# A change to a kernel

A Trainium2 kernel in raw Bass. Each change is traced through the code before it is run; then its result is given, and at the end why.

## The inputs

From the reference program:

~~~python
D_MODEL = 1024
BATCH = 1
SEQ = 2048
DEPTH = 1
D_MIX = D_MODEL
HG_WIDTH = D_MIX // 2
HG_HEAD_DIM = 128
HG_HEADS = HG_WIDTH // HG_HEAD_DIM
HG_CHUNK = 64
SW_WIDTH = D_MIX - HG_WIDTH
SW_HEAD_DIM = 64
SW_Q_HEADS = SW_WIDTH // SW_HEAD_DIM
SW_KV_HEADS = SW_Q_HEADS // 4
SW_KV_WIDTH = SW_KV_HEADS * SW_HEAD_DIM
WINDOW = 128
ROPE_THETA = 500000.0
ROPE_DIM = SW_HEAD_DIM // 4
DN_ALPHA = (2.0 * DEPTH) ** 0.25
DN_BETA = (8.0 * DEPTH) ** -0.25
LN_EPS = 1e-5
RMS_EPS = 1e-6
IN_SIZES = (HG_WIDTH, HG_WIDTH, HG_WIDTH, HG_WIDTH, SW_WIDTH, SW_KV_WIDTH, SW_KV_WIDTH, SW_WIDTH)
IN_WIDTH = sum(IN_SIZES)
IN_SPLITS = tuple(int(s) for s in np.cumsum(IN_SIZES)[:-1])
_first_inputs = first_inputs
_narrow_inputs = first_inputs
HEAD_DIM = 64
D_MIX_2 = D_MODEL
D_RWKV = D_MIX_2 // 2
D_FOX = D_MIX_2 - D_RWKV
H_RWKV = D_RWKV // HEAD_DIM
H_FOX = D_FOX // HEAD_DIM
DECAY_LORA = 64
AAA_LORA = 64
Q_BLOCK = 128
NORM_EPS = 1e-6
GN_EPS = 64e-5
GATE_COLS = D_MIX_2
def setup_inputs(seed=0):
    out = dict(first_inputs(seed))
    for name, value in second_inputs(seed + 1).items():
        if name != "x":
            out[name + "_2"] = value
    for name, value in third_inputs(seed + 2).items():
        if name != "x":
            out[name + "_3"] = value
    return out
def setup_inputs(seed=0):
    import zlib
    import numpy as np
    out = dict(_drawn_inputs(seed))
    spreads = {}
    factors = {}
    for name, (base, spread) in spreads.items():
        noise = np.random.default_rng([zlib.crc32(name.encode()), seed]).standard_normal(out[name].shape)
        drawn = base * np.exp(spread * noise) if base else spread * noise
        out[name] = __import__('jax').numpy.asarray(drawn.astype(out[name].dtype))
    for name, factor in factors.items():
        out[name] = (out[name] * factor).astype(out[name].dtype)
    return out
~~~

## The kernel

This version passes the check below. Parts that the changes do not touch are left out, as marked.

~~~python
import math
from contextlib import ExitStack
import concourse.bass as bass
import numpy as np
from concourse import mybir
F32 = mybir.dt.float32
BF16 = mybir.dt.bfloat16
F32R = mybir.dt.float32r
ALU = mybir.AluOpType
ACT = mybir.ActivationFunctionType
AX = mybir.AxisListType.X
P = 128
D = 1024
KC = D // P
SEQ = 2048
TILES = SEQ // P
BANK = 512
# ... lines 18 to 31 left out
class Stage:
    def __init__(self, nc, ctx, name):
        self.nc, self.ctx, self.name, self.sems = nc, ctx, name, []
    def sb(self, name, shape, dt=F32):
        return self.ctx.enter_context(self.nc.sbuf_tensor(f"{self.name}_{name}", shape, dt))
    def bank(self, name):
        return self.ctx.enter_context(self.nc.psum_tensor(f"{self.name}_{name}", [P, BANK], F32))
# ... lines 39 to 110 left out
class Parts:
    def __init__(self, s, name, shape):
        self.high, self.low = s.sb(f"{name}_high", shape, F32R), s.sb(f"{name}_low", shape, F32R)
    def take_low(self, dve, part, whole):
        return dve.tensor_tensor(part(self.low), whole, part(self.high).bitcast(F32), ALU.subtract)
class SplitWeights(Parts):
    def __init__(self, s, cols):
        shape = [P, KC, cols[-1][1]]
        self.high = s.sb("w_high", shape, F32R)
        with s.nc.sbuf_tensor(f"{s.name}_w_loaded", shape, F32) as loaded:
            self.loaded = loaded
        self.low = s.sb("w_low", shape, F32R)
        self.cols = cols
        self.here, self.high_ready, self.low_ready = ([s.sem(f"{n}{c}") for c in range(len(cols))] for n in ("w_here", "w_high", "w_low"))
    def load(self, sp, w_in, c, pieces):
        load_columns(sp, self.loaded, w_in, pieces, self.here[c])
    def take_high_of(self, act, c, transfers):
        lo, hi = self.cols[c]
        act.wait_ge(self.here[c], 16 * transfers)
        act.copy(self.high[:, :, lo:hi], self.loaded[:, :, lo:hi]).then_inc(self.high_ready[c], 1)
    def take_low_of(self, dve, c):
        lo, hi = self.cols[c]
        dve.wait_ge(self.high_ready[c], 1)
        self.take_low(dve, lambda ap: ap[:, :, lo:hi], self.loaded[:, :, lo:hi]).then_inc(self.low_ready[c], 1)
    def project(self, pe, out, hT, c, low_here, lo=None, hi=None):
        if lo is None:
            lo, hi = self.cols[c]
        for kc in range(KC):
            pe.matmul(out, hT.high[:, kc, :], self.high[:, kc, lo:hi], start=kc == 0, stop=False)
            pe.matmul(out, hT.high[:, kc, :], self.low[:, kc, lo:hi], start=False, stop=False)
        low_here()
        for kc in range(KC):
            last = pe.matmul(out, hT.low[:, kc, :], self.high[:, kc, lo:hi], start=False, stop=kc == KC - 1)
        return last
def shift_rows(sp, dst, src, n, here):
    whole = (P - n) // 16 * 16
    sp.dma_start(dst[n:n + whole, :], src[0:whole, :]).then_inc(here, 16)
    sp.dma_start(dst[n + whole:P, :], src[whole:P - n, :]).then_inc(here, 16)
def rows_of(eng, t):
    return bass.ds(t * P if isinstance(t, int) else eng.snap(t * P), P)
HG = 512
HG_HEADS = 4
CHUNK = 64
def hgrn(nc, x, w_in, lb_logits, hg_norm_w, masks, mixed):
    with ExitStack() as ctx:
        s = Stage(nc, ctx, "hg")
        sb, sem = s.sb, s.sem
        w = SplitWeights(s, [(c * HG, (c + 1) * HG) for c in range(4)])
        ident = sb("ident", [P, P])
        upto = sb("upto", [P, P])
        after = sb("after", [P, P])
        halves = sb("halves", [P, 2])
        span = sb("span", [P, HG])
        centre = sb("centre", [P, HG])
        half_norm = sb("half_norm", [P, HG])
        power = sb("power", [P, HG_HEADS])
        xt = [sb(f"xt{p}", [P, D]) for p in range(2)]
        hT = Parts(s, "hT", [P, KC, P])
        tanh = sb("tanh", [P, HG])
        q2 = [sb(f"q2{p}", [P, HG]) for p in range(2)]
        tanh_f = [sb(f"tanh_f{p}", [P, HG]) for p in range(2)]
        v = [sb(f"v{p}", [P, HG]) for p in range(2)]
        gate2 = [sb(f"gate2{p}", [P, HG]) for p in range(2)]
        part = sb("part", [P, HG])
        f = sb("f", [P, HG])
        k = sb("k", [P, HG])
        logf = sb("logf", [P, HG])
        e_cum = sb("e_cum", [P, HG])
        e_neg = sb("e_neg", [P, HG])
        e_rest = sb("e_rest", [P, HG])
        decay = sb("decay", [P, HG_HEADS, 2])
        qd = sb("qd", [P, HG])
        kd = sb("kd", [P, HG])
        ks = sb("ks", [P, HG])
        qdT = sb("qdT", [P, HG_HEADS, P])
        kdT = sb("kdT", [P, HG_HEADS, P])
        A = sb("A", [P, HG_HEADS, P])
# ... lines 188 to 194 stand in the diff
        pj = [s.bank(f"pj{b}") for b in range(2)]
        cum_a = s.bank("cum_a")
        rest_o = s.bank("rest_o")
        tot_i0 = s.bank("tot_i0")
        inc1 = s.bank("inc1")
        tq = s.bank("tq")
        tk = s.bank("tk")
        consts_in, low_ready = sem("consts_in"), sem("low_ready")
        x_here = [sem(f"x_here{p}") for p in range(2)]
        stored = [sem(f"stored{p}") for p in range(2)]
        set_up, set_up_act, set_up_pool = sem("set_up"), sem("set_up_act"), sem("set_up_pool")
        x_turned, hT_ready = sem("x_turned"), sem("hT_ready")
        chunk_ready, tanh_ready = sem("chunk_ready"), sem("tanh_ready")
        taken = [sem(f"taken{c}") for c in range(4)]
        f_ready, logf_ready, cum_ready, exp_ready = sem("f_ready"), sem("logf_ready"), sem("cum_ready"), sem("exp_ready")
        dec_ready, ks_ready, turned_ready = sem("dec_ready"), sem("ks_ready"), sem("turned_ready")
        qdT_ready, kdT_ready, A_done, A_ready = sem("qdT_ready"), sem("kdT_ready"), sem("A_done"), sem("A_ready")
        inc_ready, S_mid, S_end, o_done, o_ready = sem("inc_ready"), sem("S_mid"), sem("S_end"), sem("o_done"), sem("o_ready")
        ms_ready, rstd_ready, mix_ready = sem("ms_ready"), sem("rstd_ready"), sem("mix_ready")
        block = s.block()
        @block.sync
        def _(sp):
            for dst, src in ((ident[:], masks["ident"]), (upto[:], masks["chunk_upto"]), (after[:], masks["chunk_after"]),
                             (halves[:], masks["halves"]), (logits[0], row(lb_logits, 0, HG)),
                             (logits[1], lb_logits[1:2, :].to_broadcast([P, HG])),
                             (half_norm[:], row(hg_norm_w, 0, HG))):
                sp.dma_start(dst, src).then_inc(consts_in, 16)
            sp.dma_start(xt[0][:], x[0:P, :]).then_inc(x_here[0], 16)
            for c in range(4):
                w.load(sp, w_in, c, [(c * HG, c * HG, HG)])
            def step(i, hi, pi, t, ht, pt):
                if i is not None and not (isinstance(i, int) and i == TILES - 1):
                    need(sp, x_turned, 2 * i)
                    sp.dma_start(xt[1 - pi][:], x[bass.ds((i + 1) * P, P), :]).then_inc(x_here[1 - pi], 16)
                if t is not None:
                    sp.wait_ge(mix_ready, t + 1)
                    sp.dma_start(mixed[bass.ds(t * P, P), 0:HG], mix[pt][:]).then_inc(stored[pt], 16)
            pipeline(sp, step)
            for p in range(2):
                sp.wait_ge(stored[p], 16 * TILES // 2)
        @block.tensor
        def _(pe):
            pe.wait_ge(consts_in, 16 * 7)
            def turn_x(i, hi, pi):
                pe.wait_ge(x_here[pi], 16 * (hi + 1))
                need(pe, low_ready, 2 * i)
                for g in range(2):
                    for c in range(4):
                        last = pe.transpose((tq, tk)[g][:, c * P:(c + 1) * P], xt[pi][:, (4 * g + c) * P:(4 * g + c + 1) * P], ident[:])
                    last.then_inc(x_turned, 1)
            def project(i, c):
                if c == 0:
                    pe.wait_ge(hT_ready, 2 * i + 2)
                if c < 2:
                    need(pe, taken[c + 2], i)
                else:
                    pe.wait_ge(taken[c - 2], i + 1)
                if isinstance(i, int) and i == 0:
                    pe.wait_ge(w.low_ready[c], 1)
                last = w.project(pe, pj[c % 2][:], hT, c, lambda: c == 0 and pe.wait_ge(low_ready, 2 * i + 2))
                last.then_inc(chunk_ready, 1)
            def cumulate(t):
                pe.wait_ge(logf_ready, t + 1)
                need(pe, o_ready, t)
                pe.matmul(cum_a[:], upto[:], logf[:], start=True, stop=True)
                pe.matmul(rest_o[:], after[:], logf[:], start=True, stop=True)
                need(pe, S_end, t)
                for h in range(HG_HEADS):
                    last = pe.matmul(tot_i0[:, 2 * h:2 * h + 2], logf[:, h * P:(h + 1) * P], halves[:], start=True, stop=True)
# ... lines 264 to 269 left out
                    last = pe.transpose(tk[:, h * P:(h + 1) * P], kd[:, h * P:(h + 1) * P], ident[:])
                last.then_inc(turned_ready, 1)
            def attend(t):
                pe.wait_ge(qdT_ready, t + 1)
                pe.wait_ge(kdT_ready, t + 1)
                for h in range(HG_HEADS):
                    last = pe.matmul(cum_a[:, h * P:(h + 1) * P], kdT[:, h, :], qdT[:, h, :], start=True, stop=True)
                last.then_inc(A_done, 1)
            def increments(t, pt):
                pe.wait_ge(ks_ready, t + 1)
                for c, bank in ((0, tot_i0), (1, inc1)):
                    lo = c * CHUNK
                    for h in range(HG_HEADS):
                        last = pe.matmul(bank[:, h * P:(h + 1) * P], ks[lo:lo + CHUNK, h * P:(h + 1) * P],
                                         v[pt][lo:lo + CHUNK, h * P:(h + 1) * P], start=True, stop=True)
                    last.then_inc(inc_ready, 1)
            def outputs(t, pt):
                pe.wait_ge(A_ready, t + 1)
                need(pe, S_end, t)
                pe.wait_ge(S_mid, t + 1)
                for h in range(HG_HEADS):
                    cols = slice(h * P, (h + 1) * P)
                    for c in range(2):
                        lo = c * CHUNK
                        pe.matmul(rest_o[lo:lo + CHUNK, cols], qdT[:, h, lo:lo + CHUNK], S[c][:, h, :], start=True, stop=False)
                    last = pe.matmul(rest_o[:, cols], A[:, h, :], v[pt][:, cols], start=False, stop=True)
                last.then_inc(o_done, 1)
            def step(i, hi, pi, t, ht, pt):
                if i is not None:
                    turn_x(i, hi, pi)
                if t is not None:
                    cumulate(t)
                if i is not None:
                    project(i, 0)
                if t is not None:
                    turn_qk(t)
                if i is not None:
                    project(i, 1)
                if t is not None:
                    attend(t)
                    increments(t, pt)
                if i is not None:
                    project(i, 2)
                if t is not None:
                    outputs(t, pt)
                if i is not None:
                    project(i, 3)
            pipeline(pe, step)
        @block.scalar
        def _(act):
            act.wait_ge(set_up_pool, 1)
            act.activation(span[:], part[:], ACT.Tanh, scale=0.5).then_inc(set_up_act, 1)
            w.take_high_of(act, 0, 1)
            def take_x(i):
                for g in range(2):
                    act.wait_ge(x_turned, 2 * i + g + 1)
                    act.copy(hT.high[:, 4 * g:4 * g + 4, :], heads((tq, tk)[g][:], 4)).then_inc(hT_ready, 1)
            def take(i, pi, c):
                if isinstance(i, int) and i == 0 and c < 3:
                    w.take_high_of(act, c + 1, 1)
                act.wait_ge(chunk_ready, 4 * i + c + 1)
                if c in (0, 3):
                    if c == 0:
                        need(act, taken[3], i)
                    else:
                        act.wait_ge(taken[0], i + 1)
                    act.activation(tanh[:], pj[c % 2][:], ACT.Tanh, scale=0.5).then_inc(tanh_ready, 1)
                elif c == 1:
                    act.activation(tanh_f[pi][:], pj[1][:], ACT.Tanh, scale=0.5).then_inc(taken[1], 1)
# ... lines 339 to 347 stand in the diff
                    act.wait_ge(cum_ready, t + 1)
                    act.activation(e_cum[:], cum_a[:], ACT.Exp)
                    act.activation(e_neg[:], cum_a[:], ACT.Exp, scale=-1.0)
                    act.activation(e_rest[:], rest_o[:], ACT.Exp)
                    act.activation(decay[:].rearrange("p h c -> p (h c)"), tot_i0[:, 0:8], ACT.Exp).then_inc(exp_ready, 1)
                if i is not None:
                    take(i, pi, 0)
                if t is not None:
                    act.wait_ge(turned_ready, t + 1)
                    act.copy(qdT[:], heads(tq[:], 4)).then_inc(qdT_ready, 1)
                if i is not None:
                    take(i, pi, 1)
                    take(i, pi, 2)
                if t is not None:
# ... lines 362 to 367 stand in the diff
        def _(pool):
            pool.memset(power[:], -0.5)
            pool.memset(S[0][:], 0.0)
            pool.wait_ge(consts_in, 16 * 7)
            pool.tensor_tensor(part[:], logits[0], logits[1], ALU.subtract).then_inc(set_up_pool, 1)
            pool.drain()
            def step(i, hi, pi, t, ht, pt):
                if t is not None:
                    pool.wait_ge(ms_ready, t + 1)
                    pool.tensor_tensor(rstd[:], ms[:], power[:], ALU.pow).then_inc(rstd_ready, 1)
            pipeline(pool, step)
        @block.vector
        def _(dve):
            dve.wait_ge(consts_in, 16 * 7)
            dve.wait_ge(set_up_act, 1)
            dve.tensor_scalar(centre[:], span[:], 0.25, 0.75, ALU.mult, ALU.add)
            dve.tensor_scalar(half_norm[:], half_norm[:], 0.5, None, ALU.mult)
            dve.drain()
            dve.tensor_scalar(span[:], span[:], -0.25, 0.25, ALU.mult, ALU.add).then_inc(set_up, 1)
            dve.drain()
            w.take_low_of(dve, 0)
            def take_low(i):
                for g in range(2):
                    dve.wait_ge(hT_ready, 2 * i + g + 1)
                    hT.take_low(dve, lambda ap: ap[:, 4 * g:4 * g + 4, :], heads((tq, tk)[g][:], 4)).then_inc(low_ready, 1)
            def gated(i, c, dst):
                dve.wait_ge(tanh_ready, 2 * i + (1 if c == 0 else 2))
                dve.scalar_tensor_tensor(dst[:], tanh[:], 1.0, pj[c % 2][:], ALU.add, ALU.mult).then_inc(taken[c], 1)
            def update(t, c):
                dve.wait_ge(inc_ready, 2 * t + c + 1)
                bank = (tot_i0, inc1)[c]
                for h in range(HG_HEADS):
# ... lines 400 to 412 stand in the diff
                    w.take_low_of(dve, 1)
                if t is not None:
                    dve.drain()
                    dve.wait_ge(exp_ready, t + 1)
                    dve.scalar_tensor_tensor(qd[:], q2[pt][:], 0.5, e_cum[:], ALU.mult, ALU.mult)
                    dve.tensor_tensor(kd[:], k[:], e_neg[:], ALU.mult).then_inc(dec_ready, 1)
                    dve.tensor_tensor(ks[:], k[:], e_rest[:], ALU.mult).then_inc(ks_ready, 1)
                if i is not None:
                    gated(i, 0, q2[pi])
                if t is None:
                    for c in (2, 3):
                        w.take_low_of(dve, c)
                if t is not None:
                    dve.wait_ge(turned_ready, t + 1)
                    dve.tensor_copy(kdT[:], heads(tk[:], 4)).then_inc(kdT_ready, 1)
# ... lines 428 to 433 stand in the diff
                    dve.tensor_tensor(sq[:], o[:], o[:], ALU.mult)
                    dve.drain()
                    dve.tensor_reduce(ms[:], heads(sq[:], HG_HEADS), AX, ALU.add)
                    dve.drain()
                    dve.tensor_scalar(ms[:], ms[:], 1.0 / P, 1e-6, ALU.mult, ALU.add).then_inc(ms_ready, 1)
                    need(dve, stored[pt], 16 * ht)
                    dve.tensor_tensor(mix[pt][:], half_norm[:], gate2[pt][:], ALU.mult)
                    dve.wait_ge(rstd_ready, t + 1)
                    dve.tensor_tensor(heads(o[:], 4), heads(o[:], 4), spread(rstd[:], P), ALU.mult)
                    dve.drain()
                    dve.tensor_tensor(mix[pt][:], mix[pt][:], o[:], ALU.mult).then_inc(mix_ready, 1)
                if i is not None:
                    gated(i, 3, gate2[pi])
            pipeline(dve, step)
SW = 512
SW_HEADS = 8
SW_DIM = 64
SW_KV = 128
QKV = SW + 2 * SW_KV
ROPE = 8
FIRST_COL = 4 * HG
ALPHA = 2.0 ** 0.25
def window_attention(nc, x, w_in, w_out, sinks, ln_g, ln_b, rope, masks, mixed, x_out):
    with ExitStack() as ctx:
        s = Stage(nc, ctx, "sw")
        sb, sem = s.sb, s.sem
        w = SplitWeights(s, [(0, SW), (SW, QKV), (QKV, QKV + SW)])
        wo = sb("wo", [P, KC, D])
        ident = sb("ident", [P, P])
        band = [sb(f"band{p}", [P, 2 * P]) for p in range(2)]
        before = sb("before", [P, P])
        sink = sb("sink", [P, SW_HEADS])
        gain, shift = sb("gain", [P, D]), sb("shift", [P, D])
        power = sb("power", [P, 1])
        xt = [sb(f"xt{p}", [P, D]) for p in range(2)]
        xres = [sb(f"xres{p}", [P, D]) for p in range(2)]
        hgm = [sb(f"hgm{p}", [P, HG]) for p in range(2)]
        cs = [sb(f"cs{p}", [P, 2 * ROPE]) for p in range(2)]
        hT = Parts(s, "hT", [P, KC, P])
        qkv = [sb(f"qkv{p}", [P, QKV]) for p in range(2)]
        gate2 = [sb(f"gate2{p}", [P, SW]) for p in range(2)]
        tanh = sb("tanh", [P, SW])
        rot = [sb(f"rot{n}", [P, 10, ROPE]) for n in range(4)]
        vr = sb("vr", [P, 2, SW_KV])
        qT = sb("qT", [P, 4, P])
        kT = sb("kT", [P, 2, P])
        sm = sb("sm", [P, SW_HEADS, 2 * P])
        top, negtop, sinkd, expsink, total, rden = (sb(n, [P, SW_HEADS]) for n in ("top", "negtop", "sinkd", "expsink", "total", "rden"))
        pT = sb("pT", [P, 2 * SW_HEADS, P])
        oa = sb("oa", [P, SW])
        mixa = sb("mixa", [P, SW])
        mixT = sb("mixT", [P, KC, P])
        z = sb("z", [P, D])
        stats = sb("stats", [P, 2, 6])
        moments = sb("moments", [P, 2])
        rstd = sb("rstd", [P, 1])
        y = [sb(f"y{p}", [P, D]) for p in range(2)]
        pj = [s.bank(f"pj{b}") for b in range(2)]
        sc = [s.bank(f"sc{b}") for b in range(2)]
        tp = [s.bank(f"tp{b}") for b in range(2)]
        ov = s.bank("ov")
        th = s.bank("th")
        turned_banks = [pj[1], th]
        consts_in, wo_here, set_up_pool, low_ready = sem("consts_in"), sem("wo_here"), sem("set_up_pool"), sem("low_ready")
        x_here, t_here, stored = ([sem(f"{n}{p}") for p in range(2)] for n in ("x_here", "t_here", "stored"))
        x_turned, hT_ready, chunk_ready, tanh_ready = sem("x_turned"), sem("hT_ready"), sem("chunk_ready"), sem("tanh_ready")
        taken = [sem(f"taken{c}") for c in range(3)]
        roped, v_kept, qk_turned, qT_ready, kT_ready = sem("roped"), sem("v_kept"), sem("qk_turned"), sem("qT_ready"), sem("kT_ready")
        scored, masked, top_ready, p_ready, den_ready = sem("scored"), sem("masked"), sem("top_ready"), sem("p_ready"), sem("den_ready")
        p_turned, pT_act, pT_dve, weighed, mixa_ready = sem("p_turned"), sem("pT_act"), sem("pT_dve"), sem("weighed"), sem("mixa_ready")
# ... lines 504 to 521 left out
            def step(i, hi, pi, t, ht, pt):
                if i is not None:
                    need(sp, z_ready, 2 * i - 2)
                    sp.dma_start(xres[pi][:], x[bass.ds(i * P, P), :]).then_inc(t_here[pi], 16)
                    sp.dma_start(hgm[pi][:], mixed[bass.ds(i * P, P), 0:HG]).then_inc(t_here[pi], 16)
                    sp.dma_start(cs[pi][:], rope[bass.ds(i * P, P), :]).then_inc(t_here[pi], 16)
                    if not (isinstance(i, int) and i == TILES - 1):
                        need(sp, x_turned, 2 * i)
                        sp.dma_start(xt[1 - pi][:], x[bass.ds((i + 1) * P, P), :]).then_inc(x_here[1 - pi], 16)
                if t is not None:
                    sp.wait_ge(y_ready, t + 1)
                    sp.dma_start(x_out[bass.ds(t * P, P), :], y[pt][:]).then_inc(stored[pt], 16)
# ... lines 534 to 537 left out
        def _(pe):
# ... lines 539 to 571 left out
            def score(t, r):
# ... lines 573 to 578 left out
                for j in range(2):
                    for g in range(2):
                        part = slice(g * SW_DIM, (g + 1) * SW_DIM)
                        last = pe.matmul(sc[g][:, j * 2 * P:(j + 1) * 2 * P], qT[part, 2 * r + j, :], kT[part, :, :], start=True, stop=True)
# ... lines 583 to 690 left out
        def _(pool):
# ... lines 692 to 696 left out
            def rotate(t, ht, pt):
# ... lines 698 to 708 left out
                pool.tensor_tensor(x1, rot[0][:], rot[1][:], ALU.subtract)
                pool.tensor_tensor(x2, rot[2][:], rot[3][:], ALU.add).then_inc(roped, 1)
            def step(i, hi, pi, t, ht, pt):
                if i is not None:
                    rotate(i, hi, pi)
                if t is not None:
                    pool.wait_ge(var_ready, t + 1)
                    pool.tensor_tensor(rstd[:], moments[:, 1:2], power[:], ALU.pow).then_inc(rstd_ready, 1)
                    pool.wait_ge(y_scaled, t + 1)
                    pool.tensor_tensor(y[pt][:], y[pt][:], gain[:], ALU.mult)
                    pool.drain()
                    pool.tensor_tensor(y[pt][:], y[pt][:], shift[:], ALU.add).then_inc(y_ready, 1)
            pipeline(pool, step)
        @block.vector
        def _(dve):
# ... lines 724 to 730 left out
            def softmax(t, pt):
# ... lines 732 to 744 left out
                dve.tensor_tensor(by_pair(sinkd[:]), sink_by_pair, by_pair(top[:]), ALU.subtract)
# ... lines 746 to 753 left out
            def step(i, hi, pi, t, ht, pt):
# ... lines 755 to 778 left out
                if m:
# ... lines 780 to 793 left out
                    dve.tensor_scalar(y[pt][:], z[:], moments[:, 0:1], rstd[:], ALU.subtract, ALU.mult).then_inc(y_scaled, 1)
            pipeline(dve, step)
RW = 512
RW_HEADS = 8
RW_DIM = 64
# ... lines 799 to 805 left out
def rwkv(nc, x, norm_g, w_in, gate_col, par, masks, mixed):
    with ExitStack() as ctx:
# ... lines 808 to 825 left out
        e_in, e_ex, e_neg = (sb(n, [P, RW]) for n in ("e_in", "e_ex", "e_neg"))
# ... lines 827 to 833 left out
        X = sb("X", [P, RW_HEADS, P])
# ... lines 835 to 837 left out
        Z, SA, y = e_neg, e_ex, e_in
# ... lines 839 to 851 left out
        taken = [sem(f"taken{c}") for c in range(5)]
# ... lines 853 to 889 left out
            def step(i, hi, pi, t, ht, pt):
                if i is not None:
                    if not (isinstance(i, int) and i == TILES - 1):
                        front.load(sp, i + 1)
                    shift(i, pi, t is None)
                if t is not None:
                    sp.wait_ge(out_ready, t + 1)
                    sp.dma_start(mixed[bass.ds(t * P, P), 0:RW], out[pt][:]).then_inc(stored[pt], 16)
# ... lines 898 to 903 left out
        def _(pe):
# ... lines 905 to 940 left out
            def multiply(t, r):
# ... lines 942 to 946 left out
                for n, (lhs, banks) in enumerate(((bT, ((4, 5), (2, 3))[r]), (kT, ((0, 1), (4, 5))[r]))):
                    for p in (2 * r, 2 * r + 1):
                        for o in range(2):
                            part = slice(o * RW_DIM, (o + 1) * RW_DIM)
                            cols = slice((p - 2 * r) * 2 * P, (p - 2 * r + 1) * 2 * P)
                            last = pe.matmul(B[banks[o]][:, cols], lhs[part, p, :], krT[part, p, :, :].rearrange("k n t -> k (n t)"), start=True, stop=True)
# ... lines 953 to 1054 left out
        def _(act):
# ... lines 1056 to 1069 left out
            def step(i, hi, pi, t, ht, pt):
# ... lines 1071 to 1087 left out
                if m:
# ... lines 1089 to 1091 left out
                    act.activation(e_neg[:], B[3][:], ACT.Exp, scale=-1.0)
# ... lines 1093 to 1125 left out
            def step(i, hi, pi, t, ht, pt):
                pr, m = i is not None, t is not None
                if m:
                    pool.wait_ge(ss_ready, t + 1)
                    pool.tensor_tensor(rss[:], ss[:], power[:], ALU.pow).then_inc(rss_ready, 1)
                if pr and not (isinstance(i, int) and i == TILES - 1):
                    front.root(pool, i + 1)
                if m:
                    pool.wait_ge(masked, 8 * t + 8)
                    for l in range(1, LEVELS):
                        for g in range(2):
                            if l > 1:
                                pool.wait_ge(T1_done, 12 * t + 2 * (l - 1) + g - 1)
                            pool.tensor_tensor(CT[:, 4 * g:4 * g + 4, :], BA[:, 4 * g:4 * g + 4, 0, :], again(blocks[:, l, :], 4), ALU.mult).then_inc(CT_ready, 1)
                    pool.wait_ge(var_ready, t + 1)
                    pool.tensor_tensor(rstd[:], var[:], power[:], ALU.pow).then_inc(rstd_ready, 1)
            pipeline(pool, step)
        @block.vector
        def _(dve):
# ... lines 1145 to 1159 left out
            def keys(t, pt):
# ... lines 1161 to 1164 left out
                dve.scalar_tensor_tensor(tmp2[:], a[:], 1.0, k_a[:], ALU.subtract, ALU.mult)
# ... lines 1166 to 1183 left out
                tt(b[:], b[:], e_neg[:], ALU.mult)
                tt(k, k, e_neg[:], ALU.mult).then_inc(dec_ready, 1)
# ... lines 1186 to 1195 left out
            def first_level(t, g):
# ... lines 1197 to 1199 left out
                tt(XT[:, hs, :], again(ident[:], 4), X[:, hs, :], ALU.subtract).then_inc(XT_ready, 1)
            def mix_shifted(i, hi, pi, part):
                if part == 0:
                    dve.wait_ge(shifted[pi], shift_count(hi, pi))
                    tt(M[pi][:], M[pi][:], U[pi][:], ALU.subtract)
                elif part == 1:
# ... lines 1206 to 1208 left out
            def step(i, hi, pi, t, ht, pt):
# ... lines 1210 to 1229 left out
                if pr:
                    dve.wait_ge(tanh_ready, i + 1)
                    dve.scalar_tensor_tensor(gate2[pi][:], tanh, 1.0, pj[0][:], ALU.add, ALU.mult).then_inc(taken[4], 1)
                    if not m:
                        for part in range(3):
                            mix_shifted(i, hi, pi, part)
                            dve.drain()
                if m:
# ... lines 1238 to 1242 left out
                    for l in range(1, LEVELS):
                        for g in range(2):
# ... lines 1245 to 1251 left out
                            if l < LEVELS - 1:
                                tt(view(X, P, 0), view(X, P, 0), compact(B[3 * g + 1], P), ALU.subtract).then_inc(X_ready, 1)
                            tt(view(XT, rows, 1), view(XT, rows, 1), compact(B[3 * g + 2], rows), ALU.subtract).then_inc(XT_ready, 1)
# ... lines 1255 to 1270 left out
                    tt(H(y[:]), H(y[:]), spread(mean[:], RW_DIM), ALU.subtract)
# ... lines 1272 to 1289 left out
FX = 512
FX_HEADS = 8
FX_DIM = 64
def fox_project(nc, x, norm_g, w_in, q_g, k_g, b_f, masks, keysT, values, cum3, queries, gates):
    with ExitStack() as ctx:
# ... lines 1295 to 1297 left out
        with ExitStack() as early:
            part = [early.enter_context(nc.sbuf_tensor(f"fp_part{n}", [FX_HEADS, SEQ], BF16)) for n in range(3)]
# ... lines 1300 to 1308 left out
        sq = sb("sq", [P, 2 * FX])
        ms, rms = sb("ms", [P, 2 * FX_HEADS]), sb("rms", [P, 2 * FX_HEADS])
        qT = [sb(f"qT{p}", [P, 4 * P]) for p in range(2)]
        forget = sb("forget", [P, TILES, FX_HEADS])
# ... lines 1313 to 1322 left out
        taken = [sem(f"taken{c}") for c in range(5)]
# ... lines 1324 to 1330 left out
        def _(sp):
# ... lines 1332 to 1341 left out
            def step(i, hi, pi, t, ht, pt):
                if i is not None:
                    if not (isinstance(i, int) and i == TILES - 1):
                        front.load(sp, i + 1)
                    sp.wait_ge(taken[3], i + 1)
                    sp.dma_start(gates[bass.ds(i * P, P), :], gate2[pi][:]).then_inc(gate_stored[pi], 16)
                if t is not None:
                    sp.wait_ge(qT_ready, t + 1)
                    sp.dma_start(queries[bass.ds(t * P, P), :], qT[pt][:]).then_inc(stored[pt], 16)
            pipeline(sp, step)
            sp.wait_ge(parts_ready, 1)
            for n in range(3):
                sp.dma_start(cum3[n * FX_HEADS:(n + 1) * FX_HEADS, :], part[n][:]).then_inc(parts_moved, 16)
# ... lines 1355 to 1359 left out
        def _(pe):
# ... lines 1361 to 1372 left out
            def step(i, hi, pi, t, ht, pt):
                if i is not None:
                    front.turn(pe, i, (taken[3], taken[4]))
                    for c in range(2):
                        project(i, c)
                if t is not None:
                    pe.wait_ge(qk_ready, t + 1)
                    for c in range(4):
                        pe.transpose(tq[:, c * P:(c + 1) * P], qk[pt][:, c * P:(c + 1) * P], ident[:])
                    for c in range(FX_HEADS):
                        last = pe.transpose(tk[c // 4][:, (c % 4) * P:(c % 4 + 1) * P], sq[:, c * P:(c + 1) * P], ident[:])
                    last.then_inc(turned, 1)
                if i is not None:
                    for c in range(2, 5):
                        project(i, c)
            pipeline(pe, step)
            pe.wait_ge(soft_ready, 1)
            for t in range(TILES):
                last = pe.transpose(tf[t // 4][0:FX_HEADS, (t % 4) * P:(t % 4 + 1) * P], forget[:, t, :], ident[:])
            last.then_inc(forget_turned, 1)
        @block.scalar
        def _(act):
            act.wait_ge(set_up, 1)
            front.square(act, 0)
            def step(i, hi, pi, t, ht, pt):
                if i is not None:
                    front.take(act, i)
                    act.wait_ge(chunk_ready, 5 * i + 1)
                    act.copy(qk[pi][:, 0:FX], pj[0][:]).then_inc(taken[0], 1)
                if t is not None:
                    act.wait_ge(turned, t + 1)
                    need(act, stored[pt], 16 * ht)
                    act.copy(qT[pt][:], tq[:]).then_inc(qT_ready, 1)
                    for n in range(2):
                        act.copy(keysT[:, 4 * n:4 * n + 4, bass.ds(t * P, P)], heads(tk[n][:], 4)).then_inc(high_ready, 1)
                if i is not None:
                    act.wait_ge(chunk_ready, 5 * i + 3)
                    act.copy(values[:, bass.ds(i, 1), :], pj[0][:].unsqueeze(1)).then_inc(taken[2], 1)
                    if not (isinstance(i, int) and i == TILES - 1):
                        front.square(act, i + 1)
                    act.wait_ge(chunk_ready, 5 * i + 4)
                    need(act, taken[3], i)
                    act.activation(tanh[:], pj[1][:], ACT.Tanh, scale=0.5).then_inc(tanh_ready, 1)
# ... lines 1416 to 1419 left out
            act.activation(fe[:], fe[:], ACT.Ln, bias=1.0).then_inc(ln_ready, 1)
# ... lines 1421 to 1428 left out
            def step(i, hi, pi, t, ht, pt):
                if t is not None:
                    pool.wait_ge(ms_ready, t + 1)
                    pool.tensor_tensor(rms[:], ms[:], power[:], ALU.pow).then_inc(rms_ready, 1)
                if i is not None and not (isinstance(i, int) and i == TILES - 1):
                    front.root(pool, i + 1)
            pipeline(pool, step)
        @block.vector
        def _(dve):
# ... lines 1438 to 1444 left out
            def step(i, hi, pi, t, ht, pt):
                if t is not None:
                    dve.wait_ge(taken[0], t + 1)
                    dve.tensor_tensor(sq[:], qk[pt][:], qk[pt][:], ALU.mult)
                    dve.drain()
                    dve.tensor_reduce(ms[:], heads(sq[:], H), AX, ALU.add)
# ... lines 1451 to 1459 left out
                    dve.tensor_tensor(sq[:].rearrange("p (h n d) -> p h n d", h=FX_HEADS, n=2), k.unsqueeze(2).to_broadcast(twice),
# ... lines 1461 to 1465 left out
                if t is not None:
                    for n in range(2):
                        dve.wait_ge(high_ready, 2 * t + n + 1)
                        lower = keysT[FX_DIM:P, 4 * n:4 * n + 4, bass.ds(t * P, P)]
                        dve.tensor_tensor(lower, heads(tk[n][FX_DIM:P, :], 4), lower.bitcast(F32), ALU.subtract).then_inc(kT_ready, 1)
                if i is not None:
# ... lines 1472 to 1478 left out
                    dve.tensor_copy(forget[:, bass.ds(i, 1), :], pj[0][:, 0:FX_HEADS].unsqueeze(1)).then_inc(taken[4], 1)
            pipeline(dve, step)
            dve.drain()
            dve.tensor_tensor(forget[:], forget[:], again(bias[:], TILES), ALU.add)
            dve.drain()
            dve.tensor_scalar(fa[:], forget[:], -1.0, None, ALU.mult)
            dve.drain()
            dve.tensor_tensor(fe[:], forget[:], fa[:], ALU.max).then_inc(forget_ready, 1)
# ... lines 1487 to 1489 left out
            dve.tensor_tensor(forget[:], fa[:], fe[:], ALU.add).then_inc(soft_ready, 1)
# ... lines 1491 to 1497 left out
            for n in range(3):
                last = dve.tensor_copy(part[n][:], cum)
                dve.drain()
                if n < 2:
                    dve.tensor_tensor(cum, cum, part[n][:], ALU.subtract)
# ... lines 1503 to 1750 left out
            def step(i, hi, pi):
                rows = rows_of(sp, i)
                more = not (isinstance(i, int) and i >= TILES - 2)
                if more:
                    later = bass.ds((i + 2) * P if isinstance(i, int) else sp.snap((i + 2) * P), P)
                if more:
                    sp.wait_ge(turned, 2 * i + 2)
                    load_mix(later, pi)
                sp.wait_ge(y_ready, i + 1)
                sp.dma_start(x_out[rows, :], y[pi][:]).then_inc(stored[pi], 16)
                if more:
                    load_x(later, pi)
# ... lines 1763 to 1775 left out
            def step(i, hi, pi):
                if not last(i):
                    turn(i + 1, hi + pi, 1 - pi)
                pe.wait_ge(high_ready, 2 * i + 2)
                need(pe, z_ready, 2 * i - 2)
                for c in range(2):
                    if isinstance(i, int) and i == 0:
                        pe.wait_ge(w.low_ready[c], 1)
                    w.project(pe, out[pi][c][:], mixT[pi], c, lambda: c == 0 and pe.wait_ge(low_ready, 2 * i + 2)).then_inc(out_done, 1)
# ... lines 1785 to 1792 left out
            def step(i, hi, pi):
                if not last(i):
                    take_high(i + 1, 1 - pi)
                if isinstance(i, int) and i == 0:
                    w.take_high_of(act, 1, len(blocks))
                act.wait_ge(z_ready, 2 * i + 2)
                act.activation(square[:], z[:], ACT.Square, accum_out=sq_sum[:]).then_inc(squared, 1)
# ... lines 1800 to 1807 left out
            def step(i, hi, pi):
                pool.wait_ge(ms_ready, i + 1)
                pool.tensor_tensor(rms[:], ms[:], power[:], ALU.pow).then_inc(rms_ready, 1)
# ... lines 1811 to 1817 left out
            def step(i, hi, pi):
                if not last(i):
                    take_low(i + 1, 1 - pi)
                if isinstance(i, int) and i == 0:
                    w.take_low_of(dve, 1)
                    dve.wait_ge(gain_here, 16)
                dve.wait_ge(x_here[pi], 16 * (hi + 1))
                for c in range(2):
                    dve.wait_ge(out_done, 2 * i + c + 1)
                    cols = slice(c * BANK, (c + 1) * BANK)
                    dve.tensor_tensor(z[:, cols], xres[pi][:, cols], out[pi][c][:], ALU.add).then_inc(z_ready, 1)
                dve.wait_ge(squared, i + 1)
                dve.tensor_scalar(ms[:], sq_sum[:], 1.0 / D, 1e-6, ALU.mult, ALU.add).then_inc(ms_ready, 1)
                need(dve, stored[pi], 16 * hi)
                dve.wait_ge(rms_ready, i + 1)
                dve.scalar_tensor_tensor(y[pi][:], z[:], rms[:], gain[:], ALU.mult, ALU.mult).then_inc(y_ready, 1)
                dve.drain()
# ... lines 1835 to 1838 left out
BR = 256
# ... lines 1840 to 1842 left out
A_TAPS = 3
def short_mixers(nc, x, norm_w, w_in, conv_w, pool_w, pool_scale, masks, mixed):
    with ExitStack() as ctx:
# ... lines 1846 to 1864 left out
        part = [sb(f"part{n}", [P, BR]) for n in range(A_TAPS)]
# ... lines 1866 to 1876 left out
        taken = [sem(f"taken{c}") for c in range(3)]
# ... lines 1878 to 1906 left out
            def step(i, hi, pi, t, ht, pt):
                if i is not None:
                    if not (isinstance(i, int) and i == TILES - 1):
                        front.load(sp, i + 1)
                    shift(i, pi, t is None)
                if t is not None:
                    rows = rows_of(sp, t)
                    sp.wait_ge(out_ready, t + 1)
                    sp.dma_start(mixed[rows, 0:2 * BR], out[pt][:]).then_inc(stored[pt], 16)
# ... lines 1916 to 1947 left out
            def step(i, hi, pi, t, ht, pt):
                pr, m = i is not None, t is not None
                if m:
                    pool_windows(t, pt)
                if pr:
                    front.turn(pe, i)
                    project(i, 0)
                if m:
                    mix_pools(t)
                if pr:
                    project(i, 1)
                    project(i, 2)
# ... lines 1960 to 1965 left out
            def step(i, hi, pi, t, ht, pt):
                pr, m = i is not None, t is not None
                if m:
                    act.wait_ge(pool_done, t + 1)
                    act.copy(pooledT[:], pooled[:, 0:2 * P].rearrange("p (q t) -> p q t", q=2)).then_inc(pooledT_ready, 1)
                if pr:
                    front.take(act, i)
                    if not m:
                        w.take_high_of(act, 1, 2)
                    act.wait_ge(chunk_ready, 3 * i + 1)
                    need(act, taken[0], i)
                    act.copy(tmp_c[:], pj[0][:, BR:]).then_inc(c_ready, 1)
                    if not (isinstance(i, int) and i == TILES - 1):
                        front.square(act, i + 1)
                    if not m:
                        w.take_high_of(act, 2, 2)
                    act.wait_ge(chunk_ready, 3 * i + 2)
                    need(act, taken[1], i)
                    act.activation(tanh[:, 0, :], pj[1][:, BR:], ACT.Tanh, scale=0.5).then_inc(tanh_b, 1)
                    act.wait_ge(chunk_ready, 3 * i + 3)
                    act.copy(PU[pi][:], pj[0][:, 0:BR]).then_inc(u_taken, 1)
                    need(act, taken[2], i)
                    act.activation(tanh[:, 1, :], pj[0][:, BR:], ACT.Tanh, scale=0.5).then_inc(tanh_p, 1)
# ... lines 1989 to 1996 left out
            def step(i, hi, pi, t, ht, pt):
                if i is not None and not (isinstance(i, int) and i == TILES - 1):
                    front.root(pool, i + 1)
                if t is not None:
                    pool.wait_ge(pool_done, t + 1)
                    if pt == 0:
                        pool.tensor_tensor(window[:], window_later[:], zeros4[:], ALU.add)
                    pool.tensor_tensor(pu_prev[:], PU[pt][:], zeros4[:, 0:2, :].rearrange("p a b -> p (a b)"), ALU.add).then_inc(prev_kept, 1)
# ... lines 2005 to 2009 left out
        def _(dve):
# ... lines 2011 to 2018 left out
            def step(i, hi, pi, t, ht, pt):
# ... lines 2020 to 2024 left out
                if m:
                    dve.wait_ge(shifted[pt], shift_count(ht, pt))
                    for n in range(A_TAPS):
                        src = U[pt] if n == 0 else back[n - 1]
                        last = dve.tensor_tensor(part[n][:], src[:], taps[:, A_TAPS - 1 - n, :], ALU.mult)
                    last.then_inc(conved, 1)
                    dve.drain()
                    dve.tensor_tensor(part[0][:], part[0][:], part[1][:], ALU.add)
                    dve.drain()
                    dve.tensor_tensor(part[0][:], part[0][:], part[2][:], ALU.add)
                    dve.drain()
                    need(dve, stored[pt], 16 * ht)
                    dve.tensor_tensor(out[pt][:, 0:BR], part[0][:], GB[pt][:], ALU.mult)
# ... lines 2038 to 2071 left out
def recurrences(nc, x, norm_w, w_in, par, masks, mixed):
    with ExitStack() as ctx:
# ... lines 2074 to 2078 left out
        after, halves = sb("after", [P, P]), sb("halves", [P, 2])
# ... lines 2080 to 2104 left out
        o, sq = sb("o", [P, BANK]), sb("sq", [P, BANK])
# ... lines 2106 to 2113 left out
        taken = [sem(f"taken{c}") for c in range(4)]
# ... lines 2115 to 2154 left out
            def step(i, hi, pi, t, ht, pt):
                if i is not None:
                    if not (isinstance(i, int) and i == TILES - 1):
                        front.load(sp, i + 1)
                    shift(i, pi, t is None)
                if t is not None:
                    rows = rows_of(sp, t)
                    sp.wait_ge(mix_ready, 2 * t + 2)
                    sp.dma_start(mixed[rows, :], mix[pt][:]).then_inc(stored[pt], 16)
# ... lines 2164 to 2250 left out
        def _(act):
# ... lines 2252 to 2256 left out
            def step(i, hi, pi, t, ht, pt):
# ... lines 2258 to 2264 left out
                if m:
# ... lines 2266 to 2268 left out
                    act.activation(mag[:], mag[:], ACT.Ln, bias=1.0).then_inc(ln_ready, 1)
# ... lines 2270 to 2317 left out
            def step(i, hi, pi, t, ht, pt):
                pr, m = i is not None, t is not None
                if pr and not (isinstance(i, int) and i == TILES - 1):
                    front.root(pool, i + 1)
                if m:
                    pool.wait_ge(ms_ready, t + 1)
                    pool.tensor_tensor(rms[:], ms[:], power[:], ALU.pow)
                    pool.drain()
                    need(pool, stored[pt], 16 * ht)
                    pool.tensor_tensor(heads(o[:, 0:BR], 4), heads(o[:, 0:BR], 4), spread(rms[:, 0:4], GLA_V), ALU.mult)
                    pool.tensor_scalar(o[:, BR:], o[:, BR:], rms[:, 4:5], None, ALU.mult)
                    pool.tensor_tensor(G2[pt][:, 0:BR], G2[pt][:, 0:BR], gla_gain[:], ALU.mult)
                    pool.drain()
                    pool.tensor_tensor(mix[pt][:, 0:BR], o[:, 0:BR], G2[pt][:, 0:BR], ALU.mult).then_inc(mix_ready, 1)
                    pool.tensor_tensor(mix[pt][:, BR:], o[:, BR:], ssd_norm[:], ALU.mult).then_inc(mix_ready, 1)
            pipeline(pool, step)
        @block.vector
        def _(dve):
# ... lines 2336 to 2372 left out
            def step(i, hi, pi, t, ht, pt):
# ... lines 2374 to 2379 left out
                if m:
# ... lines 2381 to 2390 left out
                    dve.tensor_tensor(heads(sq[:, BR:], 4), heads(conv[:, 0:BR], 4), spread(skip[:], SSD_DIM), ALU.mult)
# ... lines 2392 to 2412 left out
                if m:
                    dve.wait_ge(o_ready, t + 1)
                    dve.tensor_tensor(o[:, BR:], o[:, BR:], sq[:, BR:], ALU.add)
# ... lines 2416 to 2418 left out
                    dve.tensor_tensor(sq[:], o[:], o[:], ALU.mult)
                    dve.drain()
                    dve.tensor_reduce(ms[:, 0:4], heads(sq[:, 0:BR], 4), AX, ALU.add)
                    dve.tensor_reduce(ms[:, 4:5], sq[:, BR:], AX, ALU.add)
# ... lines 2423 to 2511 left out
~~~

## The check

Each version is built for the chip and then run in the instruction-level simulator with its race detector on. The run must end, and the outputs must be finite and agree with the reference within bounds. A version can fail by a data race, a semaphore race, a deadlock, NaN or inf, wrong values, a read of memory that it has not written, or a refusal by the build. The simulator fills memory that was never written with NaN and refuses most reads of bytes that still belong to an earlier tile.

## Change 1, to the kernel above

~~~diff
--- before.py
+++ after.py
@@ -188,7 +188,7 @@
         S = [sb(f"S{c}", [P, HG_HEADS, P]) for c in range(2)]
         o = sb("o", [P, HG])
         logits = [n[:].rearrange("p h t -> p (h t)") for n in (A, kdT)]
-        sq = e_neg
+        sq = part
         ms = sb("ms", [P, HG_HEADS])
         rstd = sb("rstd", [P, HG_HEADS])
         mix = [sb(f"mix{p}", [P, HG]) for p in range(2)]
@@ -339,9 +339,6 @@
                 else:
                     act.copy(v[pi][:], pj[0][:]).then_inc(taken[2], 1)
             def step(i, hi, pi, t, ht, pt):
-                if t is not None:
-                    act.wait_ge(f_ready, t + 1)
-                    act.activation(logf[:], f[:], ACT.Ln).then_inc(logf_ready, 1)
                 if i is not None:
                     take_x(i)
                 if t is not None:
@@ -362,6 +359,8 @@
                     act.wait_ge(o_done, t + 1)
                     act.copy(o[:], rest_o[:]).then_inc(o_ready, 1)
                 if i is not None:
+                    act.wait_ge(f_ready, i + 1)
+                    act.activation(logf[:], f[:], ACT.Ln).then_inc(logf_ready, 1)
                     take(i, pi, 3)
             pipeline(act, step)
         @block.gpsimd
@@ -400,13 +399,14 @@
                     last = dve.scalar_tensor_tensor(S[1 - c][:, h, :], S[c][:, h, :], decay[:, h, c:c + 1], bank[:, h * P:(h + 1) * P],
                                                     ALU.mult, ALU.add)
                 last.then_inc((S_mid, S_end)[c], 1)
-            def step(i, hi, pi, t, ht, pt):
-                if t is not None:
-                    dve.wait_ge(taken[1], t + 1)
-                    dve.tensor_tensor(part[:], span[:], tanh_f[pt][:], ALU.mult)
-                    dve.drain()
-                    dve.tensor_tensor(f[:], part[:], centre[:], ALU.add).then_inc(f_ready, 1)
-                    dve.tensor_tensor(k[:], span[:], part[:], ALU.subtract)
+            def forget(i, pi):
+                dve.wait_ge(taken[1], i + 1)
+                dve.tensor_tensor(part[:], span[:], tanh_f[pi][:], ALU.mult)
+                dve.drain()
+                dve.tensor_tensor(f[:], part[:], centre[:], ALU.add).then_inc(f_ready, 1)
+                dve.tensor_tensor(k[:], span[:], part[:], ALU.subtract)
+                dve.drain()
+            def step(i, hi, pi, t, ht, pt):
                 if i is not None:
                     take_low(i)
                 if t is None:
@@ -428,6 +428,9 @@
                     dve.wait_ge(A_done, t + 1)
                     dve.tensor_tensor(A[:], heads(cum_a[:], 4), again(upto[:], 4), ALU.mult).then_inc(A_ready, 1)
                     update(t, 0)
+                if i is not None:
+                    forget(i, pi)
+                if t is not None:
                     dve.wait_ge(o_done, t + 1)
                     update(t, 1)
                     dve.wait_ge(o_ready, t + 1)
~~~

### Trace

1. Hunks in order.
   - Hunk 1: `sq = part` replaces `sq = e_neg`. Both are [P, HG] F32 SBUF tensors, so only the bytes behind `sq` move.
   - Hunk 2: ACT loses the `f_ready` wait and the Ln into `logf` for tile t at the top of its step.
   - Hunk 3: ACT gains the same pair for tile i, between the `o` copy of t and `take(i, pi, 3)`.
   - Hunk 4: DVE's `part`, `f`, `k` block becomes `forget(i, pi)`, reading `tanh_f[pi]`, with a closing drain.
   - Hunk 5: `forget(i, pi)` is called after `update(t, 0)` and before `wait_ge(o_done, t + 1)`.

2. Counts. The body of `pipeline` is left out. The guards in `step` show a first trip with t None, middle trips with t one behind i, and a last trip with i None. `forget` and the Ln run for i = 0..15, so `f_ready` and `logf_ready` each reach 16. `cumulate(t)` waits `logf_ready` at t + 1: 1 for tile 0, 16 for tile 15. The last trip has no Ln and needs none, because tile 15 was done in the trip with i = 15. The counts close.

3. First trip, i = 0: does it deadlock?
   - ACT runs `take_x(0)`, then takes 0, 1, 2, splitting weight groups 1, 2, 3 on the way, then waits `f_ready` 1.
   - DVE runs `take_low(0)`, low of group 1, `gated(0, 0)`, low of groups 2 and 3, then `forget(0)`, which waits `taken[1]` 1.
   - That increment comes from ACT's take 1, after `chunk_ready` 2, which PE supplies once `low_ready[1]` is set. DVE's wait for the high part of group 3 is met by ACT before ACT's own wait for `chunk_ready` 3.
   - PE's `project(0, 2)` needs `low_ready[2]` and `taken[0]` 1, both earlier in DVE than `forget`.
   - ACT's Ln then runs, and `take(0, 3)` follows. No cycle.

4. Middle trip, i = 5, t = 4.
   - DVE reaches `forget(5)` after `update(4, 0)`, which waits `inc_ready` 9.
   - PE gives that in `increments(4)`, before `project(5, 2)` and `outputs(4)`. `outputs(4)` waits `A_ready` 5 and `S_mid` 5, both of which DVE issues before `forget(5)`.
   - ACT copies `o` on `o_done` 5, then waits `f_ready` 6. `forget(5)` needs only `taken[1]` 6, which ACT gave in take 1 of the same trip.
   - PE's `project(5, 3)` waits `taken[1]` 6 and not the Ln. No cycle.

5. Is `f` overwritten while ACT's Ln of the previous tile reads it? Before `forget(5)`, DVE waits `exp_ready` 5. ACT issues that after `cum_ready` 5, which follows PE's `logf_ready` 5, the completion of the Ln for tile 4. That wait orders the write.

6. Is `logf` overwritten while PE reads tile 4? `cumulate(4)` contains all three printed readers. Lines 264 to 269, where `cum_ready` is likely raised, are left out. However, ACT has also waited `o_done` 5 before the Ln for tile 5, and `outputs(4)` follows `cumulate(4)` on PE. The Trainium skill, on TensorE, states that matmuls start and complete in program order, so `o_done` covers those reads.

7. `k`: DVE reads it in `kd` and `ks` of tile 4, then `forget(5)` writes tile 5's value later in the same queue. By then PE has transposed `kd` (`turned_ready` 5) and used `ks` (`inc_ready` 9), so both readers of `k` have completed. The next read is in trip 6, behind `forget`'s closing drain, which matters because the Trainium skill warns that VectorE's queue alone does not make a read after write safe.

8. `part` now carries two values. In `forget` the product is drained before `f` and `k` read it, and the second drain precedes the later `o * o` write. The square is drained, reduced, and drained again before the next `forget`. ACT's only read of `part`, the set-up Tanh, is covered by `dve.wait_ge(set_up_act, 1)`, and pool's write came before that. `part` is defined above the alias line. No stale read.

9. The removed wait at the top of ACT's step also ordered ACT behind all of DVE's previous trip. What depended on that?
   - `e_neg`: the square would have been exposed, but it now lives in `part`. The remaining readers of `e_cum`, `e_neg` and `e_rest` are `qd`, `kd`, `ks`, ahead of `forget`. Their `dec_ready` and `ks_ready` signals have passed through PE before `o_done`, which ACT waited for.
   - `decay`: `update(4, 1)` reads `decay[:, h, 1:2]` after `forget(5)`, so `f_ready` 6 no longer covers it. ACT rewrites `decay` in trip 6 by reading `tot_i0`. PE's `cumulate(5)` has `need(pe, S_end, t)` before writing those columns, and ACT cannot use them before `cum_ready` 6. The hidden body of `need` is the same helper that guards the rewrite of `tot_i0`. `S_end` 5 is raised by the last operation of `update(4, 1)`. This closes.
   - `tanh`: `need(act, taken[3], i)` guards the rewrite before take 0.
   - `o`: ACT's next copy needs `o_done`, hence `A_ready` of that tile, which DVE issues after finishing the prior tile's mix.

10. PE used the late `logf_ready` as an order too. `cum_a` and `rest_o` are rewritten after `need(pe, o_ready, t)`; `A_ready` was waited for in `outputs`. `inc1` and `tot_i0` are covered by `S_end`. `pj[0]` and `pj[1]` have `taken[2]` and `taken[3]`; `tq` and `tk` have `hT_ready`, `low_ready`, `qdT_ready` and `kdT_ready`. Each bank keeps its own guard, so no bank conflict appears.

11. `tanh_f[pi]`: written by ACT's take 1, read by `forget` in the same trip with the same parity. ACT rewrites that slot two trips later, after the `f_ready` wait. Values are the same formula with the same tile's data.

12. Semaphore overrun: `f_ready` cannot reach i + 2 before ACT passes its wait, because `forget(i + 1)` needs ACT's later `taken[1]`. `logf_ready` cannot run ahead of PE, because ACT's next Ln waits on PE through `o_done`. Each has one producer engine.

13. Operands are SBUF F32 as before, and no tensor is added. The riskiest new overlap is ACT's `decay` write against `update(t, 1)`, closed by `need(pe, S_end, t)` in `cumulate`. With no unclosed hazard among the printed lines, the forecast is a pass; the remaining doubt lies in hidden lines.

Verdict before the run: it passes the check (chance of passing: 91 in 100).

### Result

The version passed the check. It also gave the right result on a Trainium2 chip.

## Why change 1 passed

A near version failed with a data race:

~~~text
RaceCondition: Single-core race (core 0)
WRITE(hg_e_neg) without proper synchronization with prior op READ(hg_e_neg) which is DVE instruction #35, but this WRITE is only synchronized with DVE instructions through #33.
Prior Instruction I-1426 : DVE TensorReduce out=[dt.float32@hg_ms_set:[[4, 128], [1, 4]]] in=[dt.float32@hg_e_neg_set:[[512, 128], [128, 4], [1, 128]]] op=AluOpType.add axis=AxisListType.X 
Current Instruction I-1180 : ACT Activation out=[dt.float32@hg_e_neg_set:[[512, 128], [1, 512]]] in=[dt.float32@hg_cum_a_set:[[512, 128], [1, 512]], 0, -1, 0] func=ActivationFunctionType.Exp 
~~~

From that version to this one:

~~~diff
--- before.py
+++ after.py
@@ -189,5 +189,5 @@
         o = sb("o", [P, HG])
         logits = [n[:].rearrange("p h t -> p (h t)") for n in (A, kdT)]
-        sq = e_neg
+        sq = part
         ms = sb("ms", [P, HG_HEADS])
         rstd = sb("rstd", [P, HG_HEADS])
@@ -406,4 +406,5 @@
                 dve.tensor_tensor(f[:], part[:], centre[:], ALU.add).then_inc(f_ready, 1)
                 dve.tensor_tensor(k[:], span[:], part[:], ALU.subtract)
+                dve.drain()
             def step(i, hi, pi, t, ht, pt):
                 if i is not None:
~~~

The Ln into `logf` now runs at the end of the previous trip. The removed top-of-step `act.wait_ge(f_ready, t + 1)` had held ACT until DVE finished the previous trip, including its square and reduction. Without it, ACT can pass `cum_ready` and write `e_neg` for the next tile while DVE is still reducing the last one.

The line that keeps this right is `sq = part`. The near version kept `sq = e_neg`, and its message names exactly that pair: the prior read is the DVE `TensorReduce` from `hg_e_neg` into `hg_ms`, and the current write is the ACT `Exp` with scale -1 from `hg_cum_a`. ACT was ordered only through DVE #33, while the reduction is #35. The #33 bound likely comes through `S_end`, which `update(t, 1)` raises before the square and which PE awaits in `cumulate`.

With `part`, the square is written and read by DVE alone after set-up, and `dve.drain()` after the reduction orders the next `forget` write. The remaining `e_neg` reader, `kd`, precedes `ks_ready`, which PE awaits before the matmuls behind `o_done`. The rule comes from the message and code: a wait orders only what its producer had finished or had itself waited for.

The trace in hindsight. The forecast was right. Step 9 decided it: it asked what the removed wait had protected, and noted that the square in `e_neg` "would have been exposed". Step 8 closed the new home in `part`.

Step 7 overstates "used `ks` (`inc_ready` 9)": 9 marks only the first chunk's matmuls of tile 4, and 10 marks both. Its conclusion stands, since `ks_ready` already covers DVE's read of `k`.

Step 13 names `decay` as the riskiest overlap left in this version; the near version's run does not refute that, since its fault was in `e_neg`, which `sq = part` had already removed here. The `decay` order holds: `S_end` 5 precedes the `tot_i0` matmuls of `cumulate(5)`.

Steps 2, 6 and 9 leaned on the unprinted `pipeline`, `cum_ready` increment and `need`; the pass settles them for the checker.

To carry over. When a wait moves earlier in a software pipeline, list every buffer it was also protecting, scratch aliases such as `sq = e_neg` included, and find for each reader another wait that covers it, or move it to another buffer, as `sq = part` does here.
